# A change to a kernel

A Trainium2 kernel in raw Bass. Each change is traced through the code before it is run; then its result is given, and at the end why.

## The inputs

From the reference program:

~~~python
D_MODEL = 1024
BATCH = 1
SEQ = 256
DEPTH = 1
CHUNK = 64
Q_BLOCK = 128
EPS = 1e-6
FOX_HEADS = 4
FOX_DIM = 128
GDN_HEADS = 4
GDN_DK = 128
GDN_DV = 128
GDN_CONV = 4
SB_HEADS = 4
SB_DIM = 128
MEM_TOKENS = 256
MEM_HEADS = 4
MEM_DIM = 128
D_FF = 2816
FFN_CONV = 3
N_BRANCH = 3
FOX_W = FOX_HEADS * FOX_DIM
GDN_KW = GDN_HEADS * GDN_DK
GDN_VW = GDN_HEADS * GDN_DV
SB_W = SB_HEADS * SB_DIM
MEM_W = MEM_HEADS * MEM_DIM
IN_SPLITS = (
    FOX_W, FOX_W, FOX_W, FOX_HEADS,
    GDN_KW, GDN_KW, GDN_VW, GDN_HEADS, GDN_HEADS, GDN_VW,
    SB_W, SB_W, SB_W,
    N_BRANCH * D_MODEL,
)
N_IN = sum(IN_SPLITS)
RET_WIDTH = D_MODEL // 2
RET_HEADS = 4
RET_HEAD_DIM = RET_WIDTH // RET_HEADS
CONV_WIDTH = D_MODEL - RET_WIDTH
CONV_GROUPS = 8
CONV_K = 3
MIX_WIDTH = RET_WIDTH + CONV_WIDTH
IN_COLS = 4 * RET_WIDTH + 3 * CONV_WIDTH
CHUNK_2 = 128
ROPE_BASE = 10000.0
N_GROUPS = 8
EXPERTS_PER_GROUP = 8
N_EXPERTS = N_GROUPS * EXPERTS_PER_GROUP
TOP_K = 2
MOE_BLOCK = 128
def setup_inputs(seed=0):
    out = dict(first_inputs(seed))
    for name, value in second_inputs(seed + 1).items():
        if name != "x":
            out[name + "_2"] = value
    return out
def setup_inputs(seed=0):
    import zlib
    import numpy as np
    out = dict(_drawn_inputs(seed))
    spreads = {}
    factors = {'fox_qnorm': 5.192,
     'fox_knorm': 7.632,
     'gdn_onorm': 3.56,
     'gate_bias': 8.0,
     'norm_xq': 8.0,
     'norm_mem': 8.0,
     'mq_norm': 8.0,
     'mk_norm': 8.0,
     'ffn_conv_b': 4.565,
     'ret_gn_w_2': 5.577,
     'norm2_w_2': 3.207,
     'router_g_b_2': 8.0,
     'router_e_b_2': 8.0,
     'final_norm_w_2': 2.845}
    for name, (base, spread) in spreads.items():
        noise = np.random.default_rng([zlib.crc32(name.encode()), seed]).standard_normal(out[name].shape)
        drawn = base * np.exp(spread * noise) if base else spread * noise
        out[name] = __import__('jax').numpy.asarray(drawn.astype(out[name].dtype))
    for name, factor in factors.items():
        out[name] = (out[name] * factor).astype(out[name].dtype)
    return out
~~~

## The kernel

This version passes the check below. Parts that the changes do not touch are left out, as marked.

~~~python
from contextlib import ExitStack
import numpy as np
import concourse.bass as bass
from concourse import mybir
ALU = mybir.AluOpType
ACT = mybir.ActivationFunctionType
F32 = mybir.dt.float32
I32 = mybir.dt.int32
BF16 = mybir.dt.bfloat16
F32R = mybir.dt.float32r
AX = mybir.AxisListType.X
P = 128
T = 256
TT = T // P
D = 1024
DC = D // P
# ... lines 17 to 22 left out
GROUP = 4
NG = E // GROUP
MAXPASS = T // CAP
# ... lines 26 to 33 left out
def columns(*parts):
    at, n = {}, 0
    for name, width in parts:
        at[name] = slice(n, n + width)
        n += width
    return at, n
C1, NC1 = columns(("ident", P), ("ones", 256), ("inv1024", P), ("eps", 1), ("before", P), ("slots", CAP),
# ... lines 41 to 45 left out
SM, NSM = columns(("norm_mix", DC), ("norm_xq", DC), ("norm_mem", DC), ("norm_ffn", DC), ("norm1", DC),
                  ("norm2", DC), ("final", DC), ("fox_q", 1), ("fox_k", 1), ("gdn_o", 1), ("mq", 1), ("mk", 1),
                  ("ret_gn", H), ("gate_b", 3 * DC), ("gdn_conv", 48), ("ffn_conv", 6 * FC), ("ffn_b", 2 * FC),
                  ("conv2", 12), ("rows", 3))
UNITS = [f"{_w}{_u}" for _w in ("gq", "gk", "gv", "gz", "fq", "fk", "fv", "sq", "sk", "sv") for _u in range(2)]
for _b in "acb":
    UNITS += [f"g{_b}00", f"g{_b}01", f"o{_b}_0", f"g{_b}10", f"g{_b}11", f"o{_b}_1"]
UNITS += [f"{_w}{_u}" for _w in ("out0", "out1", "mk", "mq", "mv", "mo_") for _u in range(2)]
UNITS += ["U0", "U1"]
for _j in range(FC // 2):
# ... lines 56 to 62 stand in the diff
            if name not in sems:
                sems[name] = ctx.enter_context(nc.semaphore(name))
            return sems[name]
        WORDS = 57000
        arena_at = -(-nc.sbuf_base // 32) * 32
        arena = ctx.enter_context(nc.sbuf_tensor("arena", [P, WORDS], F32))
        psum = ctx.enter_context(nc.psum_tensor("psum", [P, 8, 512], F32))
        warm_out = ctx.enter_context(nc.sbuf_tensor("warm_out", [P, 16], F32))
        n_iter_i = ctx.enter_context(nc.sbuf_tensor("n_iter_i", [P, 1], I32))
        def half(v, w=T):
            return v.rearrange("p (a b) -> p a b", b=w)
        def placed(name, at, shape, dtype=F32):
            assert at + int(np.prod(shape)) <= WORDS, (name, at, shape)
            t = nc.alloc_sbuf_tensor_at(name, [P, *shape], dtype, offset=arena_at + 4 * at)
            return t[(slice(None),) * (1 + len(shape))]
        def rounded(name, at, *shape):
            return placed(name, at, shape, F32R)
        def carve(stage, at, *parts):
            tensors = {}
            for name, *shape in parts:
                tensors[name] = placed(f"{stage}_{name}", at, shape)
                at += int(np.prod(shape))
            return tensors, at
        A, FREE = carve("a", 0, ("gdn_qk", H, 2, T), ("gdn_v", H, T), ("kd", 2 * H, 2, P), ("k_in", 2 * H, P),
                        ("k_tail", 2 * H, P), ("eg", H, T))
        RING = FREE
        raw = carve("w", RING, ("raw", RAW, UNIT))[0]["raw"]
# ... lines 90 to 93 left out
        B, LATE = carve("all", RINGS_END, ("c1", NC1), ("sm", NSM), ("rb", 72), ("x", DC, T), ("h", DC, T), ("h_lo", DC, T),
                        ("sq", DC, T))
        c1, sm, rb, x, h, sq = (B[k] for k in ("c1", "sm", "rb", "x", "h", "sq"))
        H_AT = LATE - 3 * DC * T
        h_high, h_low = rounded("h_high", H_AT, DC, T), rounded("h_low", H_AT + DC * T, DC, T)
        AB, _ = carve("a", LATE, ("t", 2 * H, P), ("u", 2 * H, P), ("fox_q", H, T), ("fox_k", H, T), ("fox_v", TT, 512),
# ... lines 100 to 102 left out
        A["tmp"] = carve("a", _ - DC * ROWS_W, ("tmp", 512))[0]["tmp"]
        A["h"] = carve("a", LATE, ("h", DC, T))[0]["h"]
        A["lm"], A["xx"] = (half(sq[:, 4 * i:4 * i + 4, :].rearrange("p a b -> p (a b)"), P) for i in range(2))
        A["gsb"] = half(sq[:, 4:8, :].rearrange("p a b -> p (a b)"), 512)
        A["tmp2"] = carve("a", LATE, ("tmp2", 4, 512))[0]["tmp2"]
# ... lines 108 to 110 left out
        yb = rounded("yb_high", LATE + 9 * W4, H, T), rounded("yb_low", LATE + 8 * W4, H, T)
        A["mixed"] = carve("a", 0, ("mixed", DC, T))[0]["mixed"]
        mixed = rounded("mixed_high", 3 * W4, DC, T), rounded("mixed_low", 5 * W4, DC, T)
        M, _ = carve("m", LATE, ("mem", DC, T), ("hm_hi", DC, T), ("hm_lo", DC, T), ("q", H, T), ("k", H, T), ("v", TT, 512),
# ... lines 115 to 117 left out
        F, _ = carve("f", LATE + DC * T, ("y", 3, 2, T), ("sa", 3, T), ("act", 2, T), ("act_hi", 4, T), ("act_lo", 4, T),
# ... lines 119 to 122 left out
        R, _ = carve("r", LATE, ("cat", DC, T), ("q", H, T), ("k", H, T), ("kraw", H, T), ("v", TT, 512), ("qraw", H, T),
                     ("g", H, T), ("gb", H, T), ("gc", H, T), ("pt", 2, 384))
        R["c2"] = carve("r", 0, ("c2", NC2))[0]["c2"]
        cat = rounded("cat_high", LATE + 2 * W4, DC, T), rounded("cat_low", LATE + 4 * W4, DC, T)
        R_G = LATE + DC * T + 6 * W4
        R_END = -(-_ // 8) * 8
        r_gained = rounded("r_gained_high", R_G, DC, T), rounded("r_gained_low", R_END, DC, T)
        X, X_END = carve("x", LATE, ("lg", TT, 72), ("one_g", TT, 8), ("el", TT, E), ("r", TT, 64),
                     ("gate", TT, E), ("member", TT, E), ("rank", TT, E), ("htok", TT, D), ("s", TT, GROUP * CAP),
                     ("sg", TT, GROUP * P), ("xt", DC, P), ("sil", P), ("act", P), ("actT", P), ("yb", T),
                     ("scat", T), ("count", 80))
# ... lines 134 to 139 stand in the diff
            return c1[base:base + rows, s.start + lo:s.start + lo + n]
        def S_(name, i=0, base=0, rows=P):
            c = SM[name].start + i
            return sm[base:base + rows, c:c + 1]
        ident = C("ident")
        class Banks:
            def __init__(self, name, banks):
                self.banks, self.name, self.units = banks, name, {}
            def fill(self, pe, unit):
# ... lines 149 to 153 left out
                return psum[:, self.banks[b], :]
# ... lines 155 to 159 left out
            def wait(self, eng, unit):
                n = self.units[unit]
                eng.wait_ge(*self.full(unit))
                return psum[:, self.banks[n % len(self.banks)], :]
# ... lines 164 to 170 left out
        E_W, E_END = carve("e", 0, *((f"{nm}{b}", *shape) for b in range(2)
                                 for nm, shape in (("gu", (DC, 2, 512)), ("dn", (4, D)))))
        assert E_END == RINGS_END
        E_W["gu2"] = carve("e", X_END, ("gu2", DC, 2, 512))[0]["gu2"]
        E_W["dn2"] = carve("e", H_AT + DC * T, ("dn2", 4, D))[0]["dn2"]
        E_W["gu3_lo"] = carve("e", RINGS_END + C1_EARLY, ("gu3_lo", DC // 2, 2, 512))[0]["gu3_lo"]
        E_W["gu3_hi"] = carve("e", H_AT - DC * T, ("gu3_hi", DC // 2, 2, 512))[0]["gu3_hi"]
        E_W["dn3"] = carve("e", X_END + 2 * SLOT, ("dn3", 4, D))[0]["dn3"]
        expert_dn = [E_W[f"dn{j}"] for j in range(GROUP)]
# ... lines 180 to 196 left out
        NORMS = ("mix", "mem", "xq", "ffn", "n1", "n2", "final")
        def quarter(name, q):
            return 4 * NORMS.index(name) + q + 1
# ... lines 200 to 209 left out
        def _(pe):
# ... lines 211 to 218 left out
            def chunk_of(pair, *at):
                return [v[(slice(None), *at)] for v in pair]
            HI = (h_high, h_low)
            def split_input(name):
                return "input_low", lambda k: quarter(name, k // 2)
# ... lines 224 to 229 left out
            def unit(name, src=HI, ready=None, order=range(DC)):
                w, seen = parts(name, DC), [0]
                ps = half(proj.fill(pe, name))
                for i in range(2):
                    for k in order:
                        chunk_ready(ready, k, seen)
                        last = product(ps[:, i, :], chunk_of(w, k, slice(i * P, (i + 1) * P)), chunk_of(src, k, slice(None)),
# ... lines 237 to 239 left out
            def unit_tok(name, src=HI):
                w = parts(name, DC)
                ps = half(proj.fill(pe, name))
                for t in range(TT):
                    for k in range(DC):
                        last = product(ps[:, t, :], chunk_of(src, k, slice(t * P, (t + 1) * P)), chunk_of(w, k, slice(None)),
# ... lines 246 to 248 left out
            def unit_o(tile, u, src, ready):
# ... lines 250 to 252 left out
                for i in range(2):
                    n = 2 * (u % 2) + i
                    for k in range(H):
                        chunk_ready((ready, lambda k: k + 1) if u == 0 else None, k, seen)
                        last = product(ps[:, i, :], chunk_of(w, k, slice(n * P, (n + 1) * P)), chunk_of(src, k, slice(None)),
# ... lines 258 to 260 left out
            def mean_square(name, first=0, last=DC):
                ps = aux.fill(pe, f"ms_{name}") if first == 0 else psum[:, 4 + aux.units[f"ms_{name}"] % 4, :]
                for k in range(first, last):
                    pe.wait_ge(sem("squares"), quarter(name, k // 2))
                    ins = mm(ps[:, 0:T], C("inv1024"), sq[:, k, :], start=(k == 0), stop=(k == DC - 1))
                if last == DC:
                    aux.filled(ins, f"ms_{name}")
            def head_sums(name, ready, src, width, weights="inv128", heads=range(H)):
                for hd in heads:
                    ps = aux.fill(pe, f"{name}{hd}")
                    pe.wait_ge(sem(ready), hd + 1)
                    aux.filled(mm(ps[:, 0:width], C(weights, n=P), src(hd), start=True, stop=True), f"{name}{hd}")
# ... lines 273 to 288 left out
            for unit_name, rows_of in (("tok", ((0, 64), (1, 64))), ("tok_beta", ((2, 32),))):
                ps = aux.fill(pe, unit_name)
                for t in range(TT):
                    for j, (row, base) in enumerate(rows_of):
                        o = (len(rows_of) * t + j) * H
                        last = mm(ps[:, o:o + H], A["rows"][base:base + H, row, t * P:(t + 1) * P],
                                  ident[base:base + H, base:base + H], start=True, stop=True)
                aux.filled(last, unit_name)
            for q in range(2):
                ps = half(aux.fill(pe, f"decay{q}"))
                for i in range(2):
                    hd = 2 * q + i
                    last = mm(ps[:, i, :], C("sel", H, hd * 256, P, 64), A["rows"][64:64 + H, 0, :], start=True, stop=True)
# ... lines 302 to 306 left out
            for t in range(TT):
                for nm, src, ready in (("k", lambda hd: A["gdn_qk"][:, hd, 1, t * P:(t + 1) * P], "gdn_k"),
# ... lines 309 to 311 left out
                    for hd in range(H):
                        last = nc.tensor.transpose(ps[:, hd * P:(hd + 1) * P], src(hd), ident)
# ... lines 314 to 343 left out
            def pv(name, hd, ready, pt, v):
                ps = aux.fill(pe, f"{name}{hd}")
                pe.wait_ge(sem(ready), hd + 1)
                mm(ps[:, 0:T], v[:, 0, hd * P:(hd + 1) * P], pt[:, hd % 2, 0:T], start=True, stop=False,
                   skip_group_check=True)
                aux.filled(mm(ps[:, P:T], v[:, 1, hd * P:(hd + 1) * P], pt[:, hd % 2, T:384], start=False, stop=True,
                              skip_group_check=True), f"{name}{hd}")
# ... lines 351 to 360 left out
            def sb_sums(hd):
# ... lines 362 to 367 left out
                mm(ps[:, T:384], C("tri"), lk[:, T:384], start=False, stop=True,
                   skip_group_check=True).then_inc(sem("sb_sum"), 1)
# ... lines 370 to 459 left out
            def gate(b, hf, p):
                unit(f"g{b}{hf}{p}")
            def o_unit(b, hf, p, src, ready):
                unit_o(f"o{b}", 2 * hf + p, src, ready)
            def branch(b, src, ready, steps):
# ... lines 465 to 469 left out
                for hf in range(2):
                    for p in range(2):
                        gate(b, hf, p)
                        step()
                    for p in range(2):
                        o_unit(b, hf, p, src, ready)
# ... lines 476 to 486 left out
            branch("b", yb, "yb", [])
# ... lines 488 to 505 left out
            def mem_turn(hd):
                ps = aux.fill(pe, f"mpt{hd}")
                pe.wait_ge(sem("mem_p"), hd + 1)
                for kb in range(2):
                    for t in range(TT):
                        last = nc.tensor.transpose(ps[:, kb * T + t * P:kb * T + (t + 1) * P],
                                                   M["s"][:, hd % 2, t * T + kb * P:t * T + (kb + 1) * P], ident)
# ... lines 513 to 530 left out
            def up(c):
# ... lines 532 to 535 left out
                for g in range(2):
                    for k in range(DC):
                        chunk_ready(ready, k, seen)
                        last = product(ps[:, g, :], chunk_of(w, k, slice(g * P, (g + 1) * P)),
                                       chunk_of(f_gained if c < 2 else HI, k, slice(None)), k == 0, k == DC - 1)
# ... lines 541 to 547 left out
            def down(j):
                w = parts(f"D{j}", 2)
                ends = j == FC // 2 - 1
                steps = [(c, n) for c in range(2) for n in range(DC)]
                for c, n in sorted(steps, key=lambda step: step[1] // 2) if ends else steps:
                    if n == 0:
                        pe.wait_ge(sem("ffn_act"), 2 * j + c + 1)
                    last = product(down_ps[n // 2][:, n % 2, :], chunk_of(w, c, slice(n * P, (n + 1) * P)),
                                   chunk_of((act_high, act_low), (2 * j + c) % 4, slice(None)),
                                   j == 0 and c == 0 and n % 2 == 0, ends and c == 1, skip_group_check=True)
# ... lines 558 to 561 left out
                done[f"D{j}"] = aux.full("down3") if ends else (sem("ffn_act_used"), 2 * j + 2)
# ... lines 563 to 580 left out
            pe.wait_ge(sem("input_low"), quarter("n1", 3))
# ... lines 582 to 613 left out
                for t in range(TT):
                    mm(router_ps[t], h[:, k, t * P:(t + 1) * P], X["router_w"][:, k, :], start=(k == 0), stop=False)
            for t in range(TT):
                aux.filled(mm(router_ps[t], C("ones", 1, 0, P), rb[0:1, :], start=False, stop=True), f"router{t}")
            for t in range(TT):
                for hf in range(2):
                    ps = proj.fill(pe, f"htok{t}{hf}")
                    for i in range(4):
                        last = nc.tensor.transpose(ps[:, i * P:(i + 1) * P], h[:, 4 * hf + i, t * P:(t + 1) * P], ident)
# ... lines 623 to 630 stand in the diff
            ps = aux.fill(pe, "rank")
            mm(ps[:, 0:E], C("before"), X["member"][:, 0, :], start=True, stop=True)
            mm(ps[:, E:2 * E], C("ones", n=P), X["member"][:, 0, :], start=True, stop=False)
            mm(ps[:, E:2 * E], C("before"), X["member"][:, 1, :], start=False, stop=True)
            mm(ps[:, 2 * E:3 * E], C("ones", n=P), X["member"][:, 0, :], start=True, stop=False)
            aux.filled(mm(ps[:, 2 * E:3 * E], C("ones", n=P), X["member"][:, 1, :], start=False, stop=True), "rank")
            keep_x(2, 3)
            pe.wait_ge(sem("zeroed"), 1)
            pe.wait_ge(sem("ranked"), 1)
            pe.wait_ge(sem("n_iter"), 1)
            n_iter = pe.value_load(n_iter_i[0:1, 0:1], min_val=NG, max_val=NG * MAXPASS)
            def gate_up(i, j):
                pe.wait_ge(sem(f"gu_loaded{j}"), gu_landed(j, i))
                for k in range(DC):
                    for s in range(4):
                        last = mm(half(psum[32 * s:32 * s + 32, GU_BANK[j % 2], 0:256], P),
                                  X["xt"][:, k, CAP * j:CAP * (j + 1)],
                                  expert_gu(j, k)[:, :, s * P:(s + 1) * P], start=(k == 0), stop=(k == DC - 1))
                last.then_inc(sem("gate_up"), 1)
            with pe.Fori(0, n_iter) as i:
                pe.wait_ge(sem("placed"), i + 1)
                for c in range(DC):
                    for t in range(TT):
                        last = mm(psum[:, 4 + c // 4, (c % 4) * P:(c % 4 + 1) * P], X["htok"][:, t, c * P:(c + 1) * P],
# ... lines 655 to 660 left out
                gate_up(i, 0)
                gate_up(i, 1)
                for j in range(GROUP):
                    q = i * GROUP + (j + 1)
                    if j >= 2:
                        gate_up(i, j)
                    if j == 0:
                        pe.wait_ge(sem("places"), i + 1)
                    for t in range(TT):
                        last = nc.tensor.transpose(psum[:, 7, 256 + t * P:256 + (t + 1) * P],
                                                   X["sg"][:, t, j * P:(j + 1) * P], ident)
                    last.then_inc(sem("scatter"), 1)
                    pe.wait_ge(sem("e_act"), q)
                    nc.tensor.transpose(psum[:, GU_BANK[j % 2], 256:384], X["act"], ident).then_inc(sem("e_turned"), 1)
                    pe.wait_ge(sem("e_actT"), q)
                    pe.wait_ge(sem("scatter_kept"), q)
                    pe.wait_ge(sem(f"dn_loaded{j}"), (i + 1) * 16)
                    for c in range(4):
                        for s in range(4):
                            last = mm(psum[32 * s:32 * s + 32, 7, 0:256], X["actT"][:, CAP * c:CAP * (c + 1)],
# ... lines 681 to 699 stand in the diff
            ac = nc.scalar.activation
            def link(ins):
                chain[0] += 1
                ins.then_inc(sem("act_chain"), 1)
                act.wait_ge(sem("act_chain"), chain[0])
            warmed = [0]
            def warm(function):
                n = warmed[0]
                ac(warm_out[0:1, n:n + 1], c1[0:1, C1["eps"]], function)
                warmed[0] += 1
            def root(unit, out, n=T):
                ps = aux.wait(act, unit)[:, 0:n]
                ps = ps if n == T else half(ps)
                link(ac(out, ps, ACT.Sqrt, bias=C("eps")))
                aux.release(act, unit)
                act.sem_inc(sem("root_ready"), 1)
            def squares(name, src, ready):
                for q in range(DC // 2):
                    act.wait_ge(*ready(q))
                    ac(sq[:, 2 * q:2 * q + 2, :], src[:, 2 * q:2 * q + 2, :], ACT.Square).then_inc(sem("squares"), 1)
# ... lines 720 to 723 left out
            def gained_high(name, src, ready, gain, dst):
                for k in range(DC):
                    if k % 2 == 0:
                        act.wait_ge(*ready(k // 2))
                    ac(dst[:, k, :], src[:, k, :], ACT.Copy, scale=S_(gain, k)).then_inc(sem("gained_high"), 1)
# ... lines 729 to 738 left out
            squares("mix", x, lambda q: (sem("x_loaded"), 16))
            ahead(UNITS[0], 0)
            warm(ACT.Sqrt)
# ... lines 742 to 745 left out
            cv = lambda ch, tap: S_("gdn_conv", 4 * ch + tap)
            def conv_dst(ch):
                return A["gdn_qk"][:, ch % H, ch // H, :] if ch < 2 * H else A["gdn_v"][:, ch % H, :]
            for nm, first in (("gq", 0), ("gk", H), ("gv", 2 * H)):
                for u in range(2):
                    ps = half(proj.wait(act, f"{nm}{u}"))
                    for i in range(2):
                        ch = first + 2 * u + i
                        last = ac(conv_dst(ch), ps[:, i, :], ACT.Copy, scale=cv(ch, 3))
# ... lines 755 to 758 left out
            ac(rw[0:H, 4, :], ps[0:H, 0:T], ACT.Abs, bias=S_("rows", 0, 0, H))
            ac(rw[64:64 + H, 4, :], ps[64:64 + H, 0:T], ACT.Abs, bias=S_("rows", 2, 64, H))
            link(ac(rw[32:32 + H, 2, :], ps[32:32 + H, 0:T], ACT.Sigmoid))
            ac(rw[0:H, 4, :], rw[0:H, 4, :], ACT.Exp, scale=-1.0)
            ac(A["st"][64:64 + H, 30:31], S_("rows", 1, 64, H), ACT.Exp)
            link(ac(rw[64:64 + H, 4, :], rw[64:64 + H, 4, :], ACT.Exp, scale=-1.0))
            ac(rw[0:H, 5, :], rw[0:H, 4, :], ACT.Ln, bias=1.0)
            ac(rw[64:64 + H, 5, :], rw[64:64 + H, 4, :], ACT.Ln, bias=1.0).then_inc(sem("rows_ln"), 1)
# ... lines 767 to 772 left out
            for hd in range(H):
# ... lines 774 to 776 left out
                ac(sq[:, 2 * hd:2 * hd + 2, :], A["gdn_qk"][:, hd, :, :], ACT.Square).then_inc(sem("gdn_sq"), 1)
# ... lines 778 to 807 left out
            for hd in range(H):
                ac(sq[:, hd, :], A["fox_q"][:, hd, :], ACT.Square).then_inc(sem("fox_sq_q"), 1)
            for hd in range(H):
                ac(sq[:, H + hd, :], A["fox_k"][:, hd, :], ACT.Square).then_inc(sem("fox_sq_k"), 1)
# ... lines 812 to 819 left out
            def sb_evac(u):
# ... lines 821 to 824 left out
                else:
                    c = slice(2 * (u % 2), 2 * (u % 2) + 2)
                    link(ac(A["sb_q" if nm == "sq" else "sb_k"][:, c, :], ps, ACT.Copy, scale=SCALE if nm == "sq" else 1.0))
# ... lines 828 to 832 left out
            for t in range(TT):
                ps = aux.wait(act, f"turn_k{t}")
                for hd in range(H):
                    un = t * H + hd
                    ac(A["k_in"][:, un, :], ps[:, hd * P:(hd + 1) * P], ACT.Copy, scale=A["tok"][:, t, 16 + hd:17 + hd])
                    last = ac(A["k_tail"][:, un, :], ps[:, hd * P:(hd + 1) * P], ACT.Copy,
                              scale=A["tok"][:, t, 4 + hd:5 + hd])
                aux.emptied(last, f"turn_k{t}")
                ps = aux.wait(act, f"turn_v{t}")
                for hd in range(H):
                    un = t * H + hd
                    last = ac(A["v_in"][:, un, :], ps[:, hd * P:(hd + 1) * P], ACT.Copy,
                              scale=A["tok"][:, t, 8 + hd:9 + hd])
# ... lines 846 to 848 left out
            def solve_evac(lv, t):
                ps = aux.wait(act, f"x{lv}{t}")
                for hd in range(H):
                    un = t * H + hd
                    last = ac(A["xx"][:, un, :], ps[:, hd * P:(hd + 1) * P], ACT.Copy,
                              scale=A["tok"][:, t, 8 + hd:9 + hd])
# ... lines 855 to 857 left out
            def softmax_exp(buf, st, pre, hd, spans):
                act.wait_ge(sem(f"{pre}_max"), hd + 1)
                for t, (lo, n) in enumerate(spans):
                    last = ac(buf[:, hd % 2, lo:lo + n], buf[:, hd % 2, lo:lo + n], ACT.Exp,
                              bias=st[:, 8 * (hd % 2) + 2 + t:8 * (hd % 2) + 3 + t],
                              accum_out=st[:, 8 * (hd % 2) + 4 + t:8 * (hd % 2) + 5 + t])
# ... lines 864 to 895 left out
            def sb_log(hd):
# ... lines 897 to 904 left out
                ac(w, w, ACT.Ln, bias=1.0).then_inc(sem("sb_ln"), 1)
# ... lines 906 to 909 left out
            def gates(b, hf, p):
                if hf and not p:
                    ahead(f"o{b}_0")
                ps = half(proj.wait(act, f"g{b}{hf}{p}"))
# ... lines 914 to 916 left out
                for i in range(2):
                    br = "abc".index(b)
                    last = ac(A["gsb"][:, n % 2, i * T:(i + 1) * T], ps[:, i, :], ACT.Sigmoid,
                              bias=S_("gate_b", br * DC + hf * 4 + 2 * p + i))
# ... lines 921 to 934 left out
            for hd in range(H):
                ac(sq[:, hd, :], A["gdn_v"][:, hd, :], ACT.Square).then_inc(sem("gdn_osq"), 1)
# ... lines 937 to 945 left out
            squares("mem", M["mem"], lambda q: (sem("mem_loaded"), 16))
# ... lines 947 to 969 left out
            for u in range(2):
                ps = proj.wait(act, f"mq{u}")
                ac(M["sq_q"][:, 2 * u:2 * u + 2, :], half(ps), ACT.Square)
# ... lines 973 to 979 left out
            warm(ACT.Sqrt)
# ... lines 981 to 986 left out
            def mem_exp(hd):
# ... lines 988 to 990 left out
                for t in range(TT):
                    last = ac(M["s"][:, hd % 2, t * T:(t + 1) * T], ps[:, t, :], ACT.Exp, bias=st[:, 2 + t:3 + t],
                              accum_out=st[:, 4 + t:5 + t])
# ... lines 994 to 996 left out
            warm(ACT.Exp)
# ... lines 998 to 1008 left out
            squares("ffn", x, added(1))
            ahead("mo_1")
            warm(ACT.Sqrt)
# ... lines 1012 to 1015 left out
            def tap(c):
                if c >= 4 and c % 2 == 0:
                    ahead(f"D{c // 2 - 2}")
# ... lines 1019 to 1025 left out
                for g in range(2):
                    ch = g * FC + c
                    last = ac(F["y"][:, c % 3, g, :], ps[:, g, :], ACT.Identity, bias=S_("ffn_b", ch),
                              scale=S_("ffn_conv", 3 * ch + 2))
# ... lines 1030 to 1039 left out
            ahead(f"D{FC // 2 - 2}")
            act.wait_ge(sem("normed"), chunks("ffn"))
            gained_high("n1", x, added(2), "norm1", r_gained[0])
            squares("n1", x, added(2))
            ahead(f"D{FC // 2 - 1}")
# ... lines 1045 to 1051 left out
            warm(ACT.Sqrt)
# ... lines 1053 to 1084 left out
            for hd in range(H):
# ... lines 1086 to 1088 left out
                ac(sq[:, hd, :], R["qraw"][:, hd, :], ACT.Square).then_inc(sem("ret_d2"), 1)
            ahead("u21")
            for u in range(2):
                act.wait_ge(sem("conv_in"), u + 1)
                for i in range(2):
                    ch = 2 * u + i
                    last = ac(R["cat"][:, H + ch, :], R["gc"][:, ch, :], ACT.Copy, scale=S_("conv2", 3 * ch + 2))
# ... lines 1096 to 1112 left out
            squares("n2", x, added(3))
            warm(ACT.Sqrt)
            root("ms_n2", sq[:, 0, :])
            for t in range(TT):
                for hf in range(2):
                    ps = proj.wait(act, f"htok{t}{hf}")
                    ac(X["htok"][:, t, hf * 512:(hf + 1) * 512], ps, ACT.Copy).then_inc(sem("htok"), 1)
            warm(ACT.Exp)
            act.wait_ge(sem("group_max"), 1)
            for t in range(TT):
                last = ac(X["r"][:, t, 8:16], X["lg"][:, t, 0:8], ACT.Exp, bias=X["r"][:, t, 1:2],
                          accum_out=X["r"][:, t, 2:3])
# ... lines 1125 to 1127 left out
            warm(ACT.Silu)
            act.wait_ge(sem("n_iter"), 1)
            n_iter = act.value_load(n_iter_i[0:1, 0:1], min_val=NG, max_val=NG * MAXPASS)
            with act.Fori(0, n_iter) as i:
                act.wait_ge(sem("xt_lo"), i + 1)
                ac(X["xt"][:, 0:4, :], half(psum[:, 4, :], P), ACT.Copy).then_inc(sem("xt_lo_kept"), 1)
                for j in range(GROUP):
                    q = i * GROUP + (j + 1)
                    act.wait_ge(sem("gate_up"), q)
                    ac(X["sil"], psum[:, GU_BANK[j % 2], 0:P], ACT.Silu).then_inc(sem("e_silu"), 1)
                    act.wait_ge(sem("scatter"), q)
# ... lines 1139 to 1150 stand in the diff
            chain = [0]
            def link(ins):
                chain[0] += 1
                ins.then_inc(sem("dve_chain"), 1)
                dve.wait_ge(sem("dve_chain"), chain[0])
            roots = [0]
            def inverse_root(rs):
                roots[0] += 1
                dve.wait_ge(sem("root_ready"), roots[0])
                link(V.reciprocal(rs, rs))
            def normalise(name, src, dst, gain, parts=None):
                rs = sq[:, 0, :]
                inverse_root(rs)
                def low_part(q):
                    c = slice(2 * q, 2 * q + 2)
                    dve.wait_ge(sem("input_high"), quarter(name, q))
                    V.tensor_tensor(parts[1][:, c, :], dst[:, c, :], parts[0][:, c, :].bitcast(F32),
                                    ALU.subtract).then_inc(sem("input_low"), 1)
                for k in range(DC):
                    last = V.scalar_tensor_tensor(dst[:, k, :], src[:, k, :], S_(gain, k), rs, ALU.mult, ALU.mult)
# ... lines 1171 to 1179 left out
            def gained_low(name, src, gain, parts, k):
                dve.wait_ge(sem("gained_high"), gained(name, k))
                V.scalar_tensor_tensor(parts[1][:, k, :], src[:, k, :], S_(gain, k), parts[0][:, k, :].bitcast(F32),
# ... lines 1183 to 1202 left out
            V.tensor_scalar(A["st"][:, 24:25], S_("fox_q"), SCALE, None, ALU.mult)
# ... lines 1204 to 1206 left out
            for nm, first in (("gq", 0), ("gk", H), ("gv", 2 * H)):
                for u in range(2):
# ... lines 1209 to 1211 left out
                    for s in (1, 2, 3):
                        for i in range(2):
                            ch = first + 2 * u + i
                            o = conv_dst(ch)[:, s:T]
                            ins = V.scalar_tensor_tensor(o, ps[:, i, 0:T - s], S_("gdn_conv", 4 * ch + 3 - s), o,
# ... lines 1217 to 1228 left out
            V.tensor_scalar(rw[0:H, 4, :], ps[0:H, 0:T], S_("rows", 0, 0, H), 0.0, ALU.add, ALU.min)
            link(V.tensor_scalar(rw[64:64 + H, 4, :], ps[64:64 + H, 0:T], S_("rows", 2, 64, H), 0.0, ALU.add, ALU.max))
            V.tensor_tensor(rw[0:H, 4, :], rw[0:H, 4, :], rw[0:H, 5, :], ALU.subtract)
            link(V.tensor_tensor(rw[64:64 + H, 4, :], rw[64:64 + H, 4, :], rw[64:64 + H, 5, :], ALU.add))
            aux.emptied(V.tensor_tensor_scan(rw[0:H, 3, :], C("ones", H), rw[0:H, 4, :], 0.0, ALU.mult, ALU.add), "rows")
            link(V.tensor_scalar(rw[64:64 + H, 4, :], rw[64:64 + H, 4, :], A["st"][64:64 + H, 30:31], -1.0, ALU.mult, ALU.mult))
            dve.sem_inc(sem("fox_c"), 1)
            link(V.tensor_tensor_scan(rw[64:64 + H, 0, :], C("reset", H, base=64), rw[64:64 + H, 4, :], 0.0, ALU.mult, ALU.add))
            g4 = half(rw[64:64 + H, 0, :], CHUNK)
            V.tensor_tensor(half(rw[64:64 + H, 1, :], CHUNK),
                            g4[:, :, CHUNK - 1:CHUNK].broadcast_to([H, T // CHUNK, CHUNK]), g4,
                            ALU.subtract).then_inc(sem("gdn_tail"), 1)
            lows("fk1")
            for hd in range(H):
                rs = sq[:, 2 * hd:2 * hd + 2, :]
                inverse_root(rs)
# ... lines 1245 to 1259 left out
            for q in range(2):
                ps = half(aux.wait(dve, f"decay{q}"))
                dve.wait_ge(sem("gdn_eg"), q + 1)
                for i in range(2):
                    hd = 2 * q + i
                    for t in range(TT):
                        un = q * H + 2 * i + t
                        last = V.scalar_tensor_tensor(A["t"][:, un, :], ps[:, i, t * P:(t + 1) * P],
                                                      A["tok"][:, t, hd:hd + 1], C("chunk_mask"), ALU.subtract, ALU.add)
# ... lines 1269 to 1272 left out
            for nm, gain in (("q", A["st"][:, 24:25]), ("k", S_("fox_k"))):
                for hd in range(H):
                    rs = sq[:, (0 if nm == "q" else H) + hd, :]
                    inverse_root(rs)
# ... lines 1277 to 1279 left out
            for t in range(TT):
                for q in range(2):
# ... lines 1282 to 1284 left out
                    for i in range(2):
                        hd = 2 * q + i
                        dt = A["t"][:, 2 * hd + t, :].rearrange("p (a b) -> p a b", a=1).broadcast_to([P, 2, P])
# ... lines 1288 to 1292 left out
            def lm(lv):
                m = C("levels", lo=lv * P, n=P).rearrange("p (a b) -> p a b", a=1).broadcast_to([P, 2 * H, P])
                V.tensor_tensor(A["lm"], A["kd"][:, :, 1, :], m, ALU.mult).then_inc(sem("gdn_lm"), 1)
            def solve_sub(lv, t, nm):
                ps = half(aux.wait(dve, f"{nm}{lv}{t}"), P)
                o = A[nm][:, t * H:(t + 1) * H, :]
                src = ident.rearrange("p (a b) -> p a b", a=1).broadcast_to([P, H, P]) if lv == 0 else o
# ... lines 1300 to 1377 left out
            def sb_keep(hd):
# ... lines 1379 to 1382 left out
                V.tensor_tensor(s, s, C("sb_neg"), ALU.mult).then_inc(sem("sb_lk"), 1)
# ... lines 1384 to 1417 left out
            for hd in range(H):
# ... lines 1419 to 1425 left out
                split(yb[0][:, hd, :], yb[1][:, hd, :], o).then_inc(sem("yb"), 1)
# ... lines 1427 to 1582 left out
            for u in range(2):
                dve.wait_ge(sem("conv_tap"), u + 1)
                for s in (1, 2):
                    for i in range(2):
                        ch = 2 * u + i
                        o = R["cat"][:, H + ch, s:T]
                        last = V.scalar_tensor_tensor(o, R["gc"][:, ch, 0:T - s], S_("conv2", 3 * ch + 2 - s), o,
                                                      ALU.mult, ALU.add)
                    link(last)
            for hd in range(H):
                rs = sq[:, hd, :]
                inverse_root(rs)
                o = R["qraw"][:, hd, :]
                link(V.scalar_tensor_tensor(o, o, S_("ret_gn", hd), rs, ALU.mult, ALU.mult))
            lows("g21")
            for u in range(2):
                dve.wait_ge(sem("conv_gb"), u + 1)
                c = slice(H + 2 * u, H + 2 * u + 2)
# ... lines 1601 to 1625 left out
            def first_of_max(dst, src, top):
                for t in range(TT):
                    last = V.scalar_tensor_tensor(r[:, t, 16:24], src[:, t, :], r[:, t, top:top + 1], C("first", n=8),
# ... lines 1629 to 1635 left out
            for t in range(TT):
                oh = X["one_g"][:, t, :].rearrange("p (a b) -> p a b", b=1).broadcast_to([P, 8, 8])
# ... lines 1638 to 1651 left out
            for t in range(TT):
                oh = X["one_g"][:, t, :].rearrange("p (a b) -> p a b", b=1).broadcast_to([P, 8, 8])
                ee = r[:, t, 56:64].rearrange("p (a b) -> p a b", a=1).broadcast_to([P, 8, 8])
# ... lines 1655 to 1658 left out
            link(V.tensor_scalar(X["count"][:, 8:8 + MAXPASS - 1], C("steps"), X["count"][:, 0:1], float(NG),
# ... lines 1660 to 1662 left out
            V.tensor_copy(n_iter_i[:, :], X["count"][:, 1:2]).then_inc(sem("n_iter"), 1)
# ... lines 1664 to 1666 left out
            def places(g0):
                for t in range(TT):
                    rk = X["rank"][:, t, bass.ds(g0, GROUP)]
                    last = V.tensor_tensor(half(X["s"][:, t, :], CAP),
                                           C("slots").rearrange("p (a b) -> p a b", a=1).broadcast_to([P, GROUP, CAP]),
                                           rk.rearrange("p (a b) -> p a b", b=1).broadcast_to([P, GROUP, CAP]),
                                           ALU.is_equal)
                last.then_inc(sem("placed"), 1)
            def gated(g0):
                for t in range(TT):
                    gt = X["gate"][:, t, bass.ds(g0, GROUP)]
                    s = X["s"][:, t, :].rearrange("p (a r c) -> p a r c", a=GROUP, r=1).broadcast_to([P, GROUP, 4, CAP])
                    last = V.tensor_tensor(X["sg"][:, t, :].rearrange("p (a r c) -> p a r c", a=GROUP, r=4), s,
                                           gt.rearrange("p (a r c) -> p a r c", r=1, c=1).broadcast_to([P, GROUP, 4, CAP]),
                                           ALU.mult)
                    rk = X["rank"][:, t, bass.ds(g0, GROUP)]
# ... lines 1683 to 1698 left out
            for t in range(TT):
                oh = X["one_g"][:, t, :].rearrange("p (a b) -> p a b", b=1).broadcast_to([P, 8, 8])
                ee = r[:, t, 40:48].rearrange("p (a b) -> p a b", a=1).broadcast_to([P, 8, 8])
# ... lines 1702 to 1705 left out
            dve.wait_ge(sem("n_iter"), 1)
            n_iter = dve.value_load(n_iter_i[0:1, 0:1], min_val=NG, max_val=NG * MAXPASS)
            with dve.Fori(0, n_iter) as i:
                dve.wait_ge(sem("xt_hi"), i + 1)
                V.tensor_copy(X["xt"][:, 4:8, :], half(psum[:, 5, :], P)).then_inc(sem("xt_hi_kept"), 1)
                for j in range(GROUP):
                    q = i * GROUP + (j + 1)
                    dve.wait_ge(sem("e_silu"), q)
                    V.tensor_tensor(X["act"], X["sil"], psum[:, GU_BANK[j % 2], P:2 * P], ALU.mult).then_inc(sem("e_act"), 1)
                    dve.wait_ge(sem("down"), q)
                    V.tensor_copy(X["yb"], psum[:, 7, 0:256]).then_inc(sem("e_y"), 1)
                g0 = ((i + 1) % NG) * GROUP
                dve.wait_ge(sem("places"), i + 1)
                places(g0)
# ... lines 1720 to 1729 stand in the diff
            sp.dma_start(c1[:, 0:C1_EARLY], c1_in[:, 0:C1_EARLY]).then_inc(sem("consts_loaded"), 16)
            sp.dma_start(sm, sm_in).then_inc(sem("consts_loaded"), 16)
            for n, name in enumerate(UNITS):
                if n >= RAW:
                    sp.wait_ge(*done[UNITS[n - RAW]])
                if n == 3:
                    sp.dma_start(A["rows_w"], rows_w_in).then_inc(sem("rows_w_loaded"), 16)
                    sp.dma_start(c1[:, C1_EARLY:], c1_in[:, C1_EARLY:]).then_inc(sem("late_consts_loaded"), 16)
                    sp.dma_start(rb[0:1, :], rb_in).then_inc(sem("rb_loaded"), 16)
                if name == "mk0":
                    sp.wait_ge(sem("mixed"), 4)
                    sp.dma_start(M["mem"], mem_in).then_inc(sem("mem_loaded"), 16)
                if name == "U4":
                    sp.wait_ge(*added(0)(3))
                    sp.dma_start(R["c2"], c2_in).then_inc(sem("c2_loaded"), 16)
                    sp.dma_start(X["router_w"], router_w_in).then_inc(sem("router_w_loaded"), 16)
                sp.dma_start(raw[:, place(name), :], dense_in[n]).then_inc(loaded(name)[0], 16)
            def load_part(e, at, n, dst, landed):
                sp.dma_start(dst, experts_in[bass.ds(e, 1), :, at:at + n].rearrange("a p w -> p (a w)")
# ... lines 1749 to 1755 left out
            sp.wait_ge(sem("ret_p"), H)
            load_gate_up(0, 0)
            sp.wait_ge(sem("cat"), 2 * H)
            load_gate_up(2, 2)
            load_gate_up3(3, "gu3_lo")
            sp.wait_ge(*done[UNITS[LAST - RAW + 2]])
            load_down(0, 0)
            sp.wait_ge(*done[UNITS[LAST]])
            load_gate_up(1, 1)
            load_down(1, 1)
            sp.wait_ge(sem("normed"), chunks("n2"))
            load_down(2, 2)
            sp.wait_ge(sem("x_kept"), 4)
            load_down(3, 3)
            load_gate_up3(3, "gu3_hi")
            sp.wait_ge(sem("n_iter"), 1)
            n_iter = sp.value_load(n_iter_i[0:1, 0:1], min_val=NG, max_val=NG * MAXPASS)
            with sp.Fori(1, n_iter) as i:
                for j in range(GROUP):
                    e = sp.snap((i % NG) * GROUP + j)
                    used = i * GROUP + (j - 3)
                    sp.wait_ge(sem("gate_up"), used)
                    if j < 3:
                        load_gate_up(e, j)
                    else:
                        load_gate_up3(e, "gu3_lo")
# ... lines 1782 to 1790 stand in the diff
    c1 = np.zeros((P, NC1), np.float32)
    def put(c, at, name, v):
        c[:, at[name]] = v
    put(c1, C1, "ident", np.eye(P))
    put(c1, C1, "ones", 1.0)
    put(c1, C1, "inv128", 1.0 / P)
    put(c1, C1, "inv1024", 1.0 / D)
    put(c1, C1, "tri", i[:, None] >= i[None, :])
# ... lines 1799 to 1809 left out
    for s in LEVELS:
        lv.append((i[:, None] // (2 * s) == i[None, :] // (2 * s)) & (i[:, None] // s % 2 == 0) & (i[None, :] // s % 2 == 1))
# ... lines 1812 to 1819 left out
    put(c1, C1, "eps", EPS)
    c2 = np.zeros((P, NC2), np.float32)
    hf = P // 2
    rot = np.zeros((P, P))
    rot[i[:hf] + hf, i[:hf]] = -1.0
    rot[i[:hf], i[:hf] + hf] = 1.0
    put(c2, C2, "rot", rot)
    inv = (np.float32(10000.0) ** (-np.arange(hf, dtype=np.float32) / np.float32(hf))).astype(np.float32)
    ang = (np.arange(T, dtype=np.float32)[None, :] * inv[:, None]).astype(np.float32)
# ... lines 1829 to 1833 left out
    for hd in range(H):
        lg = np.log1p(-(2.0 ** (-5.0 - hd)))
        rel = (i[None, :] - i[:, None]).astype(np.float64)
# ... lines 1837 to 1841 left out
def kernel(**inputs):
# ... lines 1843 to 1846 left out
    def chunks(v):
        return np.ascontiguousarray(v.reshape(-1, P).T)
    def tile(w):
        return w.reshape(-1, P, w.shape[1]).transpose(1, 0, 2)
# ... lines 1851 to 1854 left out
    for name, key in (("norm_mix", "norm_mix"), ("norm_xq", "norm_xq"), ("norm_mem", "norm_mem"), ("norm_ffn", "norm_ffn"),
                      ("norm1", "norm1_w_2"), ("norm2", "norm2_w_2"), ("final", "final_norm_w_2"), ("fox_q", "fox_qnorm"),
                      ("fox_k", "fox_knorm"), ("gdn_o", "gdn_onorm"), ("mq", "mq_norm"), ("mk", "mk_norm"),
                      ("ret_gn", "ret_gn_w_2"), ("gate_b", "gate_bias"), ("ffn_b", "ffn_conv_b")):
        put(name, chunks(a[key].reshape(-1)))
    for name, key in (("gdn_conv", "gdn_conv"), ("ffn_conv", "ffn_conv"), ("conv2", "conv_w_2")):
        w = a[key][0]
        put(name, w.reshape(w.shape[0], -1, P).transpose(2, 1, 0).reshape(P, -1))
# ... lines 1863 to 1877 left out
    def lay(name, w):
        dense[ORDER[name]] = tile(w).reshape(P, UNIT)
# ... lines 1880 to 1884 left out
    for bn, b in enumerate("abc"):
        for hf in range(2):
            lay_all(f"g{b}{hf}", col["gate"][:, bn * D + hf * 512:bn * D + (hf + 1) * 512], 256)
        lay_all(f"o{b}_", a[f"w_o{b}"][0], 512)
    for hf in range(2):
        lay_all(f"out{hf}", a["w_out"][0][:, hf * 512:(hf + 1) * 512], 256)
        lay_all(f"o2{hf}", wo2[:, hf * 512:(hf + 1) * 512], 256)
    lay_all("mk", a["w_mkv"][0][:, 0:512], 256)
    lay_all("mv", a["w_mkv"][0][:, 512:1024], 256)
    lay_all("mq", a["w_mq"][0], 256)
    lay_all("mo_", a["w_mo"][0], 512)
    up, dn = a["w_up"][0], a["w_down"][0]
    for c in range(FC):
        lay(f"U{c}", np.concatenate([up[:, c * P:(c + 1) * P], up[:, (FC + c) * P:(FC + c + 1) * P]], 1))
    for j in range(FC // 2):
        lay(f"D{j}", dn[j * 256:(j + 1) * 256])
    for j, name in enumerate(("q2", "k2", "v2", "g2", "gb2", "gc2", "u2")):
        lay_all(name, win2[:, j * 512:(j + 1) * 512], 256)
# ... lines 1903 to 1908 stand in the diff
    ev[:, :, 0] = gub[:, :, 0:4].reshape(E, P, SLOT)
    ev[:, :, 1] = gub[:, :, 4:8].reshape(E, P, SLOT)
    ev[:, :, 2] = a["w_down_2"][0].reshape(E, 4, P, D).transpose(0, 2, 1, 3).reshape(E, P, SLOT)
    del gub
    def features(v):
        return np.ascontiguousarray(v[0].T.reshape(DC, P, T).transpose(1, 0, 2))
    nc = bacc.Bacc("TRN2", target_bir_lowering=False, num_devices=1, dynamic_dma_scratch_size=1024)
# ... lines 1916 to 1926 stand in the diff
~~~

## The check

Each version is built for the chip and then run in the instruction-level simulator with its race detector on. The run must end, and the outputs must be finite and agree with the reference within bounds. A version can fail by a data race, a semaphore race, a deadlock, NaN or inf, wrong values, a read of memory that it has not written, or a refusal by the build. The simulator fills memory that was never written with NaN and refuses most reads of bytes that still belong to an earlier tile. The race detector takes semaphore waits and drains, with what follows from them, as order. Queue order serves between TensorE's matmuls and transposes, except in the row-tile case below; on another engine it does not order a compute instruction's write after an earlier compute instruction's read, whatever the distance. It also counts as data races, when nothing orders them, two engines on one PSUM bank and 32-partition quadrant, reads included; two matmuls from different row tiles of one tiling mode into one bank and quadrant; and two Pool instructions in which different Q7 cores both read or both write the same 16 partitions, the cores being counted from each operand's start partition. A wait on an engine's compute instruction covers its earlier compute instructions. Most reads of SBUF or PSUM bytes last written under another tensor's name are refused, padding included.

## Change 1, to the kernel above

~~~diff
--- before.py
+++ after.py
@@ -56,7 +56,7 @@
     UNITS += [f"U{_c}" for _c in (2 * _j + 2, 2 * _j + 3) if _c < FC] + [f"D{_j}"]
 UNITS += [f"{_w}{_u}" for _w in ("q2", "k2", "v2", "gc2", "u2", "gb2", "g2", "o20", "o21") for _u in range(2)]
 ORDER = {name: n for n, name in enumerate(UNITS)}
-def program(nc, c1_in, c2_in, sm_in, rb_in, x_in, mem_in, dense_in, rows_w_in, router_w_in, experts_in, out):
+def program(nc, c1_in, c2_in, sm_in, rb_in, x_in, mem_in, dense_in, rows_w_in, router_w_in, final_w_in, experts_in, out):
     with ExitStack() as ctx:
         sems = {}
         def sem(name):
@@ -134,6 +134,10 @@
         X["zero"] = placed("x_zero", X_END, (P,), BF16)
         X_END += P // 2
         X["router_w"] = carve("x", X_END + 2 * SLOT, ("router_w", DC, 72))[0]["router_w"]
+        tok_w = carve("y", 0, ("w", D))[0]["w"]
+        tok_sq = carve("y", H_AT + 2 * DC * T, ("sq", TT, 4, T))[0]["sq"]
+        tok_out = carve("y", H_AT, ("out", TT, D))[0]["out"]
+        tok_st = X["r"].rearrange("p a b -> p (a b)")
         def C(name, rows=P, lo=0, n=None, base=0):
             s = C1[name]
             n = s.stop - s.start if n is None else n
@@ -623,8 +627,12 @@
                     proj.filled(last, f"htok{t}{hf}")
             def keep_x(*banks):
                 for b in banks:
-                    mm(psum[:, b, :], ident, x[:, 2 * b:2 * b + 2, :].rearrange("p a b -> p (a b)"), start=True, stop=False,
-                       skip_group_check=True).then_inc(sem("x_kept"), 1)
+                    for t in range(TT):
+                        for i in range(2):
+                            o = t * T + i * P
+                            last = mm(psum[:, b, o:o + P], x[:, 2 * b + i, t * P:(t + 1) * P], ident, start=(o == 0),
+                                      stop=False, skip_group_check=True)
+                    last.then_inc(sem("x_kept"), 1)
             pe.wait_ge(sem("htok"), 4)
             keep_x(0, 1)
             pe.wait_ge(sem("member"), 1)
@@ -681,19 +689,14 @@
                                       expert_dn[j][:, c, s * T:(s + 1) * T], start=(c == 0), stop=(c == 3))
                     last.then_inc(sem("down"), 1)
                     pe.wait_ge(sem("e_y"), q)
-                    for d in range(2):
+                    for t in range(TT):
                         for s in range(4):
-                            last = mm(psum[:, s, d * T:(d + 1) * T], X["yb"][32 * s:32 * s + 32, d * P:(d + 1) * P],
-                                      X["scat"][32 * s:32 * s + 32, :], start=False, stop=False, skip_group_check=True)
+                            last = mm(psum[:, s, t * T:(t + 1) * T], X["scat"][32 * s:32 * s + 32, t * P:(t + 1) * P],
+                                      X["yb"][32 * s:32 * s + 32, :], start=False, stop=False, skip_group_check=True)
             for b in range(4):
                 last = mm(psum[:, b, 0:2], X["zero"][:, 0:P], X["zero"][:, 0:2], start=False, stop=True,
                           skip_group_check=True)
             last.then_inc(sem("moe_done"), 1)
-            ps = psum[:, 4, :]
-            for k in range(DC):
-                pe.wait_ge(sem("squares"), quarter("final", k // 2))
-                last = mm(ps[:, 0:T], C("inv1024"), sq[:, k, :], start=(k == 0), stop=(k == DC - 1))
-            last.then_inc(sem("ms_final"), 1)
         @block.scalar
         def _(act):
             chain = [0]
@@ -1139,12 +1142,12 @@
                     ac(X["scat"], psum[:, 7, 256:512], ACT.Copy).then_inc(sem("scatter_kept"), 1)
                     act.wait_ge(sem("e_turned"), q)
                     ac(X["actT"], psum[:, GU_BANK[j % 2], 256:384], ACT.Copy).then_inc(sem("e_actT"), 1)
+            warm(ACT.Sqrt)
             act.wait_ge(sem("moe_done"), 1)
-            for q in range(DC // 2):
-                ac(sq[:, 2 * q:2 * q + 2, :], half(psum[:, q, :]), ACT.Square).then_inc(sem("squares"), 1)
-            warm(ACT.Sqrt)
-            act.wait_ge(sem("ms_final"), 1)
-            ac(sq[:, 0, :], psum[:, 4, 0:T], ACT.Sqrt, bias=C("eps")).then_inc(sem("root_ready"), 1)
+            for t in range(TT):
+                last = ac(tok_sq[:, t, :, :], psum[:, 0:4, t * T:(t + 1) * T], ACT.Square, accum_out=tok_st[:, t:t + 1])
+            link(last)
+            ac(tok_st[:, 2:4], tok_st[:, 0:2], ACT.Sqrt, scale=1.0 / D, bias=C("eps")).then_inc(sem("root_ready"), 1)
         @block.vector
         def _(dve):
             V = nc.vector
@@ -1720,10 +1723,14 @@
                 dve.wait_ge(sem("placed"), i + 2)
                 gated(g0)
             dve.wait_ge(sem("moe_done"), 1)
-            inverse_root(sq[:, 0, :])
-            for k in range(DC):
-                V.scalar_tensor_tensor(h[:, k, :], half(psum[:, k // 2, :])[:, k % 2, :], S_("final", k), sq[:, 0, :], ALU.mult,
-                                       ALU.mult).then_inc(sem("result"), 1)
+            dve.wait_ge(sem("final_w_loaded"), 16)
+            inverse_root(tok_st[:, 2:4])
+            for t in range(TT):
+                for hf in range(2):
+                    c = slice(hf * 512, (hf + 1) * 512)
+                    V.scalar_tensor_tensor(half(tok_out[:, t, c]), psum[:, 2 * hf:2 * hf + 2, t * T:(t + 1) * T],
+                                           tok_st[:, 2 + t:3 + t], half(tok_w[:, c]), ALU.mult, ALU.mult).then_inc(
+                                               sem("result"), 1)
         @block.sync
         def _(sp):
             sp.dma_start(x, x_in).then_inc(sem("x_loaded"), 16)
@@ -1782,9 +1789,12 @@
                         load_gate_up3(e, "gu3_hi")
                     sp.wait_ge(sem("down"), used)
                     load_down(e, j)
+            sp.wait_ge(sem("gate_up"), n_iter * GROUP)
+            sp.dma_start(tok_w, final_w_in).then_inc(sem("final_w_loaded"), 16)
             for q in range(4):
-                sp.wait_ge(sem("result"), 2 * (q + 1))
-                sp.dma_start(out[:, 2 * q:2 * q + 2, :], h[:, 2 * q:2 * q + 2, :]).then_inc(sem("stored"), 16)
+                sp.wait_ge(sem("result"), q + 1)
+                o = (slice(None), q // 2, slice(q % 2 * 512, (q % 2 + 1) * 512))
+                sp.dma_start(out[o], tok_out[o]).then_inc(sem("stored"), 16)
             sp.wait_ge(sem("stored"), 64)
 def constants():
     i = np.arange(P)
@@ -1903,6 +1913,7 @@
     router_w = np.ascontiguousarray(tile(np.concatenate(
         [a["router_g_w_2"][0], a["router_e_w_2"][0].transpose(1, 0, 2).reshape(D, E)], 1)))
     rb = np.ascontiguousarray(np.concatenate([a["router_g_b_2"][0], a["router_e_b_2"][0].reshape(-1)])[None, :])
+    final_w = np.ascontiguousarray(np.broadcast_to(a["final_norm_w_2"].reshape(1, D), (P, D)).astype(f32))
     experts = np.empty((E, P, 3 * SLOT), f32)
     ev = experts.reshape(E, P, 3, SLOT)
     gub = np.stack([a["w_gate_2"][0], a["w_up_2"][0]], 2).reshape(E, DC, P, 1024).transpose(0, 2, 1, 3)
@@ -1916,11 +1927,11 @@
     arrays, args = {}, []
     for name, v in (("c1", c1), ("c2", c2), ("small", sm), ("router_b", rb), ("x_t", features(a["x"])),
                     ("mem_t", features(a["mem"])), ("dense", dense), ("rows_w", rows_w), ("router_w", router_w),
-                    ("experts", experts)):
+                    ("final_w", final_w), ("experts", experts)):
         arrays[name] = v
         args.append(nc.dram_tensor(name, v.shape, mybir.dt.from_np(v.dtype), kind="ExternalInput").ap())
-    args.append(nc.dram_tensor("out_t", (P, DC, T), F32, kind="ExternalOutput").ap())
+    args.append(nc.dram_tensor("out_t", (P, TT, D), F32, kind="ExternalOutput").ap())
     program(nc, *args)
     r = run_bass_kernel_spmd(nc, [arrays], core_ids=[0])
     got = r.results[0]["out_t"]
-    return np.ascontiguousarray(got.transpose(1, 0, 2).reshape(D, T).T)[None]
+    return np.ascontiguousarray(got.transpose(1, 0, 2).reshape(T, D))[None]
~~~

### Trace

1. The hunks, in order.
- `program` gains `final_w_in`.
- New names: `tok_w` (1024 words at 0), `tok_sq` (2048 words at `H_AT + 2*DC*T`), `tok_out` (2048 words at `H_AT`), and `tok_st`, a view of `X["r"]`.
- `keep_x`: four 128-column matmuls per bank 0..3 with `x` as lhsT; `x_kept` +1 per bank.
- Expert scatter: operands swapped, output `psum[:, s, t*T:(t+1)*T]`.
- The PE final mean-square block goes, with its `squares` waits and `ms_final`.
- ACT tail: `warm` moved up, two Squares over banks 0..3 with `accum_out`, `link`, Sqrt.
- DVE tail: waits on `final_w_loaded`, four ops into `tok_out`, `result` counts to 4.
- SP: load of `tok_w`, four stores.
- Host: `final_w`, output shape (P, TT, D).

2. `keep_x` values. For bank b, `o` runs 0, 128, 256, 384 as (t,i) = (0,0), (0,1), (1,0), (1,1). `x[:, 2b+i, tP:(t+1)P].T @ ident` gives [token, feature]. Column `t*256 + i*128 + p` of bank b holds feature `256b + 128i + p` of token tile t. `start=(o == 0)` only: the Trainium skill, page "PSUM — Partial Sum Buffer", states that a first matmul clears the written-bits of the whole bank on the quadrants it writes, and that later matmuls without the flag overwrite where the bit is clear. The three later blocks overwrite and set their bits, so all 512 columns are ready to accumulate.

3. `x_kept`. It is incremented on the last matmul of each bank, four in all, so `sp.wait_ge(sem("x_kept"), 4)` is met. That wait covers all 16 reads of `x` before `gu3_hi` overwrites `H_AT - DC*T`. All 16 use full 128 rows, so queue order serves.

4. Scatter. `yb[32s:32s+32, :]` is [slot, features s*256..s*256+255], from `expert_dn[j][:, c, s*T:(s+1)*T]`. `scat[32s:32s+32, tP:(t+1)P]` is [slot, token]. The product is [128 tokens, 256 features] into bank s at column `t*256`, matching step 2. Row tile s writes bank s only; t=0 and t=1 in one bank come from the same row tile. The waits `scatter_kept` ≥ q and `e_y` ≥ q stand before both reads. Later rewrites of `scat` and `yb` follow `scatter` and `down` increments of later PE instructions. No fault in this hunk.

5. Removed waits. PE loses the `squares` and ACT loses `ms_final`; nothing printed still waits on either for "final". `root_ready` still gets one increment and `inverse_root` one more count. Bank 4 is no longer touched in the tail.

6. ACT tail, order. `act.wait_ge(sem("moe_done"), 1)` precedes the reads of banks 0..3. `tok_sq` lies at `LATE - 3*2048 + 2*2048 = LATE - 2048`, the bytes of `sq`. The last accesses to `sq` (norm "n2") feed `h`, the router, and so the whole expert loop; `moe_done` follows from them. `tok_sq` is written and never read. The Square input is [128, 4, 256] over four banks; it is a read, and the one-bank limit is stated for matmul outputs. The Trainium skill, page "SBUF — State Buffer", records PSUM reads with a step of one 2 KiB row landing in the next bank. `link(last)` orders the accumulator outputs before the Sqrt. `chain[0]` is a build-time count, and no `link` is printed inside the ACT loop.

7. The moved `warm(ACT.Sqrt)`. The number of calls is unchanged. It writes its own column of `warm_out` and reads `c1` "eps". Does `gu3_lo`, placed at `RINGS_END + C1_EARLY`, cover "eps"? "eps" is the fourth column group and `warm` is used at the kernel's start, when only `c1[:, 0:C1_EARLY]` is loaded, so it is in the early part.

8. `tok_st`. Columns 0..3 are `r[:, 0, 0:4]`, same tensor name. ACT writes 0 and 1 by `accum_out`, then 2 and 3. Earlier DVE uses of `r` include lines 1699–1701 (`r[:, t, 40:48]`), which come before the DVE loop; PE waits on `e_act` and `e_y` from that loop, and `moe_done` comes after, so these reads are covered. Do `places` or `gated` read `r` in the last trip? The printed lines read `rank`, `s`, `gate` and `C("slots")` only; the end of `gated` is left out. Does `accum_out` add onto an old value in columns 0..1? The Trainium skill says only that results are added into the engine's accumulator; the builder's reset behaviour for a three-dimensional input is not printed. As written, t=0 sums 4×256 = 1024 squares of one token, and `scale=1.0 / D` with eps gives the root mean square.

9. Bank sharing between ACT and DVE. DVE's first PSUM read follows `inverse_root`, which waits on `root_ready`, raised by the Sqrt after both Squares. The two engines never read banks 0..3 together.

10. DVE tail. `V.reciprocal(rs, rs)` on [128, 2] is linked before use as a pointer scalar. For t=0, hf=0: out `half(tok_out[:, 0, 0:512])` [128, 2, 256], input banks 0..1 columns 0..255, features 0..511. For t=1, hf=1: banks 2..3 columns 256..511, features 512..1023, scalar `tok_st[:, 3:4]`. One tensor input is in PSUM, one in SBUF, all at partition 0: legal. `tok_out` covers the bytes of `h`; `dn2` sits at `H_AT + DC*T`, above it, and ends at `H_AT + 2048 + SLOT`-scale size that must be counted: `dn2` is 4×1024 = 4096 words, from `H_AT + 2048` to `H_AT + 6144 = LATE`.

11. That corrects step 6: the bytes of `tok_sq` were last written as `dn2`, not `sq`. Its last readers are the j=2 down matmuls, before `moe_done`; its last DMA was awaited through `dn_loaded2`. ACT only writes there, after `moe_done`, so the overlap is ordered and no stale-name read occurs. `tok_out` ends exactly at `H_AT + 2048` and does not touch `dn2`; the last readers of `h` are the router and `htok` matmuls, long before.

12. `tok_w`. Words 0..1023 are the start of `gu0`. `gate_up` counts one per (i, j): 4 after trip 0, `n_iter*4` after the last (64 with n_iter = 16 if E is 64). `sp.wait_ge(sem("gate_up"), n_iter * GROUP)` is the final value and covers all reads of `gu0`; the last DMA into `gu0` was awaited by `gu_loaded0` before those matmuls. `dn0` starts at word 8192. DVE reads `tok_w` under its own name after `final_w_loaded` ≥ 16. The wait uses a register expression after the loop; waits such as `(i + 1) * 16` show the form, and its lowering outside the loop is not printed.

13. Stores. `result` reaches q+1 after op (t, hf) = (q//2, q%2), the slice stored. `stored` totals 64. Host: `out_t[p, t, d]` transposed to [t, p, d] gives token `128t + p`.

14. Weighing. No fault follows from the printed lines. The riskiest new access is the DMA of `tok_w` over `gu0`, closed by `sp.wait_ge(sem("gate_up"), n_iter * GROUP)`; next is `tok_sq` over `dn2`, closed by the `moe_done` wait. Remaining risk lies in the build's handling of multi-bank operands and `accum_out`. The version is expected to pass.

Verdict before the run: it passes the check (chance of passing: 77 in 100).

### Result

The version passed the check. It also gave the right result on a Trainium2 chip.

## Why change 1 passed

A near version failed with a data race:

~~~text
PsumBankConflict: PSUM bank conflict (core 0): DVE READ(psum) and the earlier Activation READ(psum) both use PSUM bank 0, partitions 0-31, and nothing orders them: the earlier instruction is Activation instruction #740 and engine DVE is only synchronized with Activation instructions through #739.
Prior Instruction I-7918 : ACT Activation out=[dt.float32@y_sq_160_set:[[1024, 128], [1, 1024]], dt.float32@x_r_143_set+1:[[128, 128], [1, 1]]] in=[dt.float32@psum_set+256:[[4096, 128], [512, 4], [1, 256]], 0, 1, 0] func=ActivationFunctionType.Square  update:S[act_chain]++1
[cut]
~~~

From that version to this one:

~~~diff
--- before.py
+++ after.py
@@ -136,5 +136,5 @@
         X["router_w"] = carve("x", X_END + 2 * SLOT, ("router_w", DC, 72))[0]["router_w"]
         tok_w = carve("y", 0, ("w", D))[0]["w"]
-        tok_sq = carve("y", H_AT + 2 * DC * T, ("sq", 4, T))[0]["sq"]
+        tok_sq = carve("y", H_AT + 2 * DC * T, ("sq", TT, 4, T))[0]["sq"]
         tok_out = carve("y", H_AT, ("out", TT, D))[0]["out"]
         tok_st = X["r"].rearrange("p a b -> p (a b)")
@@ -1146,6 +1146,7 @@
             act.wait_ge(sem("moe_done"), 1)
             for t in range(TT):
-                link(ac(tok_sq, psum[:, 0:4, t * T:(t + 1) * T], ACT.Square, accum_out=tok_st[:, t:t + 1]))
-                ac(tok_st[:, 4 + t:5 + t], tok_st[:, t:t + 1], ACT.Sqrt, scale=1.0 / D, bias=C("eps")).then_inc(sem("root_ready"), 1)
+                last = ac(tok_sq[:, t, :, :], psum[:, 0:4, t * T:(t + 1) * T], ACT.Square, accum_out=tok_st[:, t:t + 1])
+            link(last)
+            ac(tok_st[:, 2:4], tok_st[:, 0:2], ACT.Sqrt, scale=1.0 / D, bias=C("eps")).then_inc(sem("root_ready"), 1)
         @block.vector
         def _(dve):
@@ -1724,10 +1725,10 @@
             dve.wait_ge(sem("moe_done"), 1)
             dve.wait_ge(sem("final_w_loaded"), 16)
+            inverse_root(tok_st[:, 2:4])
             for t in range(TT):
-                inverse_root(tok_st[:, 4 + t:5 + t])
                 for hf in range(2):
                     c = slice(hf * 512, (hf + 1) * 512)
                     V.scalar_tensor_tensor(half(tok_out[:, t, c]), psum[:, 2 * hf:2 * hf + 2, t * T:(t + 1) * T],
-                                           tok_st[:, 4 + t:5 + t], half(tok_w[:, c]), ALU.mult, ALU.mult).then_inc(
+                                           tok_st[:, 2 + t:3 + t], half(tok_w[:, c]), ALU.mult, ALU.mult).then_inc(
                                                sem("result"), 1)
         @block.sync
~~~

The most fragile place is the tail, where ScalarE and VectorE both read PSUM banks 0..3. The check counts two engines on one bank and quadrant as a race, reads included. The Trainium skill, page "PSUM — Partial Sum Buffer", agrees: on trn2 a ScalarE read beside a VectorE read of one bank and quadrant raises a collision even at disjoint columns, and readers can get wrong data.

Here both Squares are issued first, `link(last)` waits for the second, and one Sqrt over `tok_st[:, 0:2]` raises `root_ready`. VectorE passes `inverse_root(tok_st[:, 2:4])` before its first `scalar_tensor_tensor`, so all ScalarE reads of the banks are complete.

The near version raised `root_ready` once per token tile and called `inverse_root` inside the `t` loop. The message names I-7918, Activation #740: a Square reading `psum_set+256` over 4 banks and accumulating into `x_r_143_set+1`, which is the t=1 Square. VectorE was synchronised only through #739, likely the t=0 Sqrt. The printed text does not show the VectorE instruction; it is likely t=0, hf=0, reading columns 0..255 of banks 0..1 while the Square reads columns 256..511. The near version on a chip: not run.

The trace in hindsight. Step 9 decided it, though step 14 ranked `tok_w` and `tok_sq` as riskier and omitted the bank sharing.

Step 11 closed `tok_out` on a wrong ground: "the last readers of `h` are the router and `htok` matmuls, long before". `gu3_hi` holds 4×2×512 = 4096 words, from `H_AT - 2048` to `H_AT + 2048`, so it covers `tok_out` and is read by `gate_up(i, 3)` in the last trip. `dve.wait_ge(sem("moe_done"), 1)` orders the write.

Step 7 inferred the extent of `C1_EARLY`, whose definition is left out, and step 8 left the unprinted end of `gated` open. The correct result, on the chip too, settles for this kernel the multi-bank reads, `accum_out` and the `n_iter * GROUP` wait.

To carry over. When a change makes ScalarE and VectorE read the same PSUM banks tile by tile, check that every ScalarE read and every VectorE read of one bank and quadrant are ordered against each other, as here, where VectorE's first read waits on an instruction after ScalarE's last read; disjoint columns do not separate them. For a new name placed over old bytes, add up the extent of every tensor carved nearby to find the last holder.
